# Rescheduling of the attention script and the second feed-forward product: factor transposes, gate finishing, split sigmoid, tile bank order, query squares, last form

A Trainium2 kernel in raw Bass, reviewed for correctness before it was run.

## The reference

~~~python
import jax, jax.numpy as jnp
from jax import lax
import numpy as np
D_MODEL = 1024
BATCH = 1
SEQ = 512
DEPTH = 1
HEAD_DIM = 64
DSA_HEADS = 8
DSA_LATENT = 128
IDX_HEADS = 8
IDX_DIM = 32
DSA_TOPK_MAX = 256
NSA_HEADS = 8
NSA_KV_HEADS = 2
NSA_GROUP = NSA_HEADS // NSA_KV_HEADS
CMP_LEN = 32
CMP_STRIDE = 16
CMP_HIDDEN = 128
SLC_LEN = 64
SLC_TOPN = 16
WINDOW = 512
FORCE_BONUS = 1e6
Q_BLOCK = 128
D_FF = 4 * D_MODEL
RMS_EPS = 1e-6
NEG_INF = -1e30
WIDTH_A = DSA_HEADS * HEAD_DIM
WIDTH_B = NSA_HEADS * HEAD_DIM
NSA_KV_W = NSA_KV_HEADS * HEAD_DIM
COL_SIZES = (WIDTH_A, DSA_LATENT, IDX_HEADS * IDX_DIM, IDX_DIM, IDX_HEADS,
             WIDTH_B, 6 * NSA_KV_W, 3 * NSA_HEADS, 2 * D_MODEL)
D_IN = WIDTH_A + DSA_LATENT + IDX_HEADS * IDX_DIM + IDX_DIM + IDX_HEADS + WIDTH_B + 6 * NSA_KV_W + 3 * NSA_HEADS + 2 * D_MODEL
kernel_name = "hybrid_dsa_nsa_gated_block"
def rms_norm(x, g):
    xf = x.astype(jnp.float32)
    y = xf * lax.rsqrt(jnp.mean(xf * xf, axis=-1, keepdims=True) + RMS_EPS)
    return (y * g.astype(jnp.float32)).astype(x.dtype)
def alibi_slopes(n_heads):
    return jnp.asarray(2.0 ** (-8.0 * np.arange(1, n_heads + 1) / n_heads), dtype=jnp.float32)
def masked_softmax(s, valid):
    p = jax.nn.softmax(jnp.where(valid, s, NEG_INF), axis=-1)
    return jnp.where(valid, p, 0.0)
def split_cols(a, sizes):
    out, start = [], 0
    for n in sizes:
        out.append(a[..., start:start + n])
        start += n
    return out
def to_blocks(a, nb):
    return a.reshape((a.shape[0], nb, Q_BLOCK) + a.shape[2:]).swapaxes(0, 1)
def from_blocks(a):
    a = a.swapaxes(0, 1)
    return a.reshape((a.shape[0], a.shape[1] * a.shape[2]) + a.shape[3:])
def dsa_mixer(q, c_kv, q_idx, k_idx, w_idx, g_q, g_k, g_lat, w_uk, w_uv):
    B, S = q.shape[0], q.shape[1]
    nb = S // Q_BLOCK
    topk = min(DSA_TOPK_MAX, S // 4)
    c = rms_norm(c_kv, g_lat)
    k = rms_norm(c @ w_uk, g_k)
    v = c @ w_uv
    q = rms_norm(q, g_q)
    w_idx = w_idx * (IDX_HEADS ** -0.5 * IDX_DIM ** -0.5)
    slopes = alibi_slopes(DSA_HEADS)
    bi = jnp.arange(B)[:, None, None]
    s_pos = jnp.arange(S)
    def block(args):
        qb, qib, wb, start = args
        t = start + jnp.arange(Q_BLOCK)
        logits = jnp.einsum('bthd,bsd->bths', qib, k_idx).astype(jnp.float32)
        score = jnp.einsum('bths,bth->bts', jax.nn.relu(logits), wb.astype(jnp.float32))
        score = jnp.where((s_pos[None, :] <= t[:, None])[None], score, -jnp.inf)
        _, idx = lax.top_k(score, topk)
        ks = k[bi, idx]
        vs = v[bi, idx]
        dist = (t[None, :, None] - idx).astype(jnp.float32)
        s = jnp.einsum('bthd,btkd->bthk', qb, ks).astype(jnp.float32) * (HEAD_DIM ** -0.5)
        s = s - slopes[None, None, :, None] * dist[:, :, None, :]
        p = masked_softmax(s, (dist >= 0)[:, :, None, :])
        return jnp.einsum('bthk,btkd->bthd', p.astype(vs.dtype), vs)
    starts = jnp.arange(nb, dtype=jnp.int32) * Q_BLOCK
    out = lax.map(block, (to_blocks(q, nb), to_blocks(q_idx, nb), to_blocks(w_idx, nb), starts))
    return from_blocks(out).reshape(B, S, WIDTH_A)
def nsa_mixer(q, kv, gates, g_q, g_kc, g_ks, g_kw, pe_cmp, phi_k1, phi_k2, phi_v1, phi_v2):
    B, S = q.shape[0], q.shape[1]
    KH, G, dh = NSA_KV_HEADS, NSA_GROUP, HEAD_DIM
    nb = S // Q_BLOCK
    scale = dh ** -0.5
    q = rms_norm(q.reshape(B, S, KH, G, dh), g_q)
    k_c, v_c, k_s, v_s, k_w, v_w = [a.reshape(B, S, KH, dh) for a in split_cols(kv, (NSA_KV_W,) * 6)]
    k_s = rms_norm(k_s, g_ks)
    k_w = rms_norm(k_w, g_kw)
    slopes = alibi_slopes(NSA_HEADS).reshape(KH, G)
    pos = jnp.arange(S)
    n_cmp = (S - CMP_LEN) // CMP_STRIDE + 1
    cmp_start = jnp.arange(n_cmp) * CMP_STRIDE
    blk_pos = cmp_start[:, None] + jnp.arange(CMP_LEN)[None, :]
    def compress(a, w1, w2):
        blocks = a[:, blk_pos] + pe_cmp[None, None, :, None, :]
        blocks = blocks.transpose(0, 1, 3, 2, 4).reshape(B, n_cmp, KH, CMP_LEN * dh)
        return jax.nn.gelu(blocks @ w1) @ w2
    kc = rms_norm(compress(k_c, phi_k1, phi_k2), g_kc)
    vc = compress(v_c, phi_v1, phi_v2)
    valid_c = (cmp_start + CMP_LEN - 1)[None, :] <= pos[:, None]
    s_c = jnp.einsum('bsgqd,bcgd->bsgqc', q, kc).astype(jnp.float32) * scale
    p_c = masked_softmax(s_c, valid_c[None, :, None, None, :])
    o_cmp = jnp.einsum('bsgqc,bcgd->bsgqd', p_c.astype(vc.dtype), vc)
    n_slc = S // SLC_LEN
    slc_start = jnp.arange(n_slc) * SLC_LEN
    overlap = ((cmp_start[:, None] < slc_start[None, :] + SLC_LEN)
               & (cmp_start[:, None] + CMP_LEN > slc_start[None, :])).astype(jnp.float32)
    imp = jnp.einsum('bsgqc,cj->bsgj', p_c, overlap)
    cur = pos // SLC_LEN
    blk = jnp.arange(n_slc)
    future = blk[None, :] > cur[:, None]
    forced = (blk[None, :] == 0) | (blk[None, :] == cur[:, None]) | (blk[None, :] == cur[:, None] - 1)
    imp = jnp.where(future[None, :, None, :], -jnp.inf,
                    imp + jnp.where(forced, FORCE_BONUS, 0.0)[None, :, None, :])
    n_top = min(SLC_TOPN, n_slc)
    _, sel = lax.top_k(imp, n_top)
    kb = k_s.reshape(B, n_slc, SLC_LEN, KH, dh).transpose(0, 3, 1, 2, 4)
    vb = v_s.reshape(B, n_slc, SLC_LEN, KH, dh).transpose(0, 3, 1, 2, 4)
    kw_pad = jnp.pad(k_w, ((0, 0), (WINDOW, 0), (0, 0), (0, 0)))
    vw_pad = jnp.pad(v_w, ((0, 0), (WINDOW, 0), (0, 0), (0, 0)))
    bi = jnp.arange(B)[:, None, None, None]
    gi = jnp.arange(KH)[None, None, :, None]
    win_len = WINDOW + Q_BLOCK
    def block(args):
        qb, selb, start = args
        t = start + jnp.arange(Q_BLOCK)
        ks = kb[bi, gi, selb]
        vs = vb[bi, gi, selb]
        kpos = selb[..., None] * SLC_LEN + jnp.arange(SLC_LEN)
        dist = (t[None, :, None, None, None] - kpos).astype(jnp.float32)
        s = jnp.einsum('btgqd,btgnld->btgqnl', qb, ks).astype(jnp.float32) * scale
        s = s - slopes[None, None, :, :, None, None] * dist[:, :, :, None]
        s = s.reshape(B, Q_BLOCK, KH, G, n_top * SLC_LEN)
        valid = (dist >= 0).reshape(B, Q_BLOCK, KH, 1, n_top * SLC_LEN)
        p = masked_softmax(s, valid).reshape(B, Q_BLOCK, KH, G, n_top, SLC_LEN)
        o_slc = jnp.einsum('btgqnl,btgnld->btgqd', p.astype(vs.dtype), vs)
        kw = lax.dynamic_slice_in_dim(kw_pad, start, win_len, axis=1)
        vw = lax.dynamic_slice_in_dim(vw_pad, start, win_len, axis=1)
        wpos = start - WINDOW + jnp.arange(win_len)
        wd = t[:, None] - wpos[None, :]
        wvalid = (wd >= 0) & (wd < WINDOW) & (wpos[None, :] >= 0)
        s_w = jnp.einsum('btgqd,bsgd->btgqs', qb, kw).astype(jnp.float32) * scale
        s_w = s_w - slopes[None, None, :, :, None] * wd.astype(jnp.float32)[None, :, None, None, :]
        p_w = masked_softmax(s_w, wvalid[None, :, None, None, :])
        o_win = jnp.einsum('btgqs,bsgd->btgqd', p_w.astype(vw.dtype), vw)
        return o_slc, o_win
    starts = jnp.arange(nb, dtype=jnp.int32) * Q_BLOCK
    o_slc, o_win = lax.map(block, (to_blocks(q, nb), to_blocks(sel, nb), starts))
    o_slc = from_blocks(o_slc)
    o_win = from_blocks(o_win)
    g = jax.nn.sigmoid(gates.reshape(B, S, KH, G, 3))
    o = g[..., 0:1] * o_cmp + g[..., 1:2] * o_slc + g[..., 2:3] * o_win
    return o.reshape(B, S, WIDTH_B)
def setup_inputs(seed: int = 0) -> dict:
    key = jax.random.key(seed)
    ks = jax.random.split(key, 24)
    f32 = jnp.float32
    L, dh = DEPTH, HEAD_DIM
    def nrm(k, shape, scale):
        return jax.random.normal(k, shape, f32) * scale
    def gain(k, n):
        return 1.0 + 0.05 * jax.random.normal(k, (DEPTH, n), f32)
    return {
        "x": nrm(ks[0], (BATCH, SEQ, D_MODEL), 1.0),
        "g_mix": gain(ks[1], D_MODEL),
        "w_in": nrm(ks[2], (L, D_MODEL, D_IN), D_MODEL ** -0.5),
        "g_q_a": gain(ks[3], dh),
        "g_k_a": gain(ks[4], dh),
        "g_lat_a": gain(ks[5], DSA_LATENT),
        "w_uk_a": nrm(ks[6], (L, DSA_LATENT, dh), DSA_LATENT ** -0.5),
        "w_uv_a": nrm(ks[7], (L, DSA_LATENT, dh), DSA_LATENT ** -0.5),
        "g_q_b": gain(ks[8], dh),
        "g_kc_b": gain(ks[9], dh),
        "g_ks_b": gain(ks[10], dh),
        "g_kw_b": gain(ks[11], dh),
        "pe_cmp_b": nrm(ks[12], (L, CMP_LEN, dh), 0.1),
        "phi_k1_b": nrm(ks[13], (L, CMP_LEN * dh, CMP_HIDDEN), (CMP_LEN * dh) ** -0.5),
        "phi_k2_b": nrm(ks[14], (L, CMP_HIDDEN, dh), CMP_HIDDEN ** -0.5),
        "phi_v1_b": nrm(ks[15], (L, CMP_LEN * dh, CMP_HIDDEN), (CMP_LEN * dh) ** -0.5),
        "phi_v2_b": nrm(ks[16], (L, CMP_HIDDEN, dh), CMP_HIDDEN ** -0.5),
        "w_up_a": nrm(ks[17], (L, WIDTH_A, D_MODEL), WIDTH_A ** -0.5),
        "w_up_b": nrm(ks[18], (L, WIDTH_B, D_MODEL), WIDTH_B ** -0.5),
        "w_out": nrm(ks[19], (L, D_MODEL, D_MODEL), D_MODEL ** -0.5),
        "g_mlp": gain(ks[20], D_MODEL),
        "w_ff1": nrm(ks[21], (L, D_MODEL, D_FF), D_MODEL ** -0.5),
        "w_ff2": nrm(ks[22], (L, D_FF, D_MODEL), D_FF ** -0.5),
    }
def reference(x, g_mix, w_in, g_q_a, g_k_a, g_lat_a, w_uk_a, w_uv_a, g_q_b, g_kc_b, g_ks_b, g_kw_b,
              pe_cmp_b, phi_k1_b, phi_k2_b, phi_v1_b, phi_v2_b, w_up_a, w_up_b, w_out, g_mlp, w_ff1, w_ff2):
    B, S = x.shape[0], x.shape[1]
    for l in range(DEPTH):
        h = rms_norm(x, g_mix[l])
        proj = h @ w_in[l]
        q_a, c_a, qi_a, ki_a, wi_a, q_b, kv_b, gate_b, gate_m = split_cols(proj, COL_SIZES)
        o_a = dsa_mixer(q_a.reshape(B, S, DSA_HEADS, HEAD_DIM), c_a,
                        qi_a.reshape(B, S, IDX_HEADS, IDX_DIM), ki_a, wi_a,
                        g_q_a[l], g_k_a[l], g_lat_a[l], w_uk_a[l], w_uv_a[l])
        o_b = nsa_mixer(q_b, kv_b, gate_b, g_q_b[l], g_kc_b[l], g_ks_b[l], g_kw_b[l],
                        pe_cmp_b[l], phi_k1_b[l], phi_k2_b[l], phi_v1_b[l], phi_v2_b[l])
        gate_a_m, gate_b_m = split_cols(gate_m, (D_MODEL, D_MODEL))
        merged = jax.nn.sigmoid(gate_a_m) * (o_a @ w_up_a[l]) + jax.nn.sigmoid(gate_b_m) * (o_b @ w_up_b[l])
        x = x + merged @ w_out[l]
        h2 = rms_norm(x, g_mlp[l])
        x = x + jnp.square(jax.nn.relu(h2 @ w_ff1[l])) @ w_ff2[l]
    return x
_drawn_inputs = setup_inputs
def setup_inputs(seed=0):
    import zlib
    import numpy as np
    out = dict(_drawn_inputs(seed))
    spreads = {}
    factors = {'g_q_a': 5.941,
     'g_k_a': 7.701,
     'g_lat_a': 3.301,
     'g_q_b': 8.0,
     'g_kc_b': 23.464,
     'g_ks_b': 8.0,
     'g_kw_b': 8.0,
     'pe_cmp_b': 3.113}
    for name, (base, spread) in spreads.items():
        noise = np.random.default_rng([zlib.crc32(name.encode()), seed]).standard_normal(out[name].shape)
        drawn = base * np.exp(spread * noise) if base else spread * noise
        out[name] = __import__('jax').numpy.asarray(drawn.astype(out[name].dtype))
    for name, factor in factors.items():
        out[name] = (out[name] * factor).astype(out[name].dtype)
    return out
~~~

## The kernel before

This version passed the check below.

Parts that the change does not touch are left out, as marked.

~~~python
from contextlib import ExitStack
import concourse.bass as bass
from concourse import mybir
F32 = mybir.dt.float32
F32R = mybir.dt.float32r
ALU = mybir.AluOpType
ACT = mybir.ActivationFunctionType
AX = mybir.AxisListType
P = 128
BANK = 512
SLC_LEN, SLC_TOPN, WINDOW, TOPK_MAX = 64, 16, 512, 256
CMP_LEN, CMP_STRIDE = 32, 16
EPS = 1e-6
MASKED = 1e33
FUTURE = -3.0e38
TAKEN = -3.4e38
S, D, DH, LAT = 512, 1024, 64, 128
H, KH, IH, ID = 8, 2, 8, 32
G = H // KH
WA = WB = H * DH
KVW = KH * DH
FF, HID = 4 * D, 128
TT, KT = S // P, D // P
Q_A = 0
IDX = WA
Q_B = IDX + LAT + IH * ID + ID + IH
KV = Q_B + WB
GATE_M = KV + 6 * KVW + 3 * H
C_IDX, C_KV1, C_QB, C_KV2 = range(4)
PROJ = [(IDX, Q_B - IDX), (KV, 3 * KVW), (Q_B, WB), (KV + 3 * KVW, 3 * KVW + 3 * H)]
SLOT = 1024
SLOTS = 4
AHEAD = SLOTS - 1
PARTS = 2
SINGLE = 16
QUADS = range(SINGLE // 4, FF // (4 * P))
STEPS = [(half, quad) for half in range(2) for quad in QUADS]
FORMS_PLAIN = {3: 8, 5: 9, 6: 10, 8: 11, 9: 12, 11: 13, 12: 14, 14: 15}
Y_ADDED_AT = {1: [0], 2: [2, 3], 5: [4], 6: [6]}
def panel_list():
    panels = []
    for c0, n in PROJ:
        panels += [("w_in", k, 2, c0, n) for k in range(0, KT, 2)]
    def gates(m):
        return [("w_in", 0, KT, GATE_M + m * D + i * P, P) for i in range(KT)]
    panels += gates(1)
    for half in range(2):
        panels += [("w_in", k, KT // 2, Q_A + half * 2 * P, 2 * P) for k in (0, KT // 2)]
    panels += gates(0)
    for w in ("w_up_b", "w_up_a"):
        panels += [(w, 0, 4, i * 2 * P, 2 * P) for i in range(4)]
    panels += [("w_out", 0, KT, i * P, P) for i in range(KT)]
    panels += [("w_ff1", 0, KT, i * P, P) for i in range(FF // P)]
    panels += [("w_ff2", i, 1, 0, D) for i in range(SINGLE)]
    for half, quad in STEPS:
        panels += [("w_ff2", 4 * quad, 4, half * 4 * P + m * 2 * P, 2 * P) for m in range(2)]
    return panels
R_GMLP, R_LAT = 0, KT
R_QA, R_KA, R_QB, R_KS, R_KW, R_KC = range(KT + 1, KT + 7)
R_PE = KT + 7
R_PX = R_PE + CMP_LEN // 2
NG = R_PX + CMP_LEN // 2
XG = S + 8
FILL = ([0, 2, 1, 5, 3, 2, 3, 4], [3, 2, 2, 5, 0, 1, 1, 3], [0, 3, 0, 0, 1, 2, 1, 2], [2, 1, 5, 0, 1, 2, 0, 3],
        [3, 0, 3, 0, 0, 4, 2, 4], [2, 0, 4, 0, 0, 2, 2, 3], [3, 0, 4, 0, 2, 3, 1, 3], [4, 3, 0, 0, 3, 1, 4, 0],
        [2, 2, 2, 3, 5, 1, 3, 3], [2, 1, 4, 0, 2, 0, 1, 1], [0, 1, 6, 0, 0, 4, 0, 3], [2, 3, 0, 0, 0, 2, 2, 0],
        [1, 3, 0, 1])
TOPK_ROUNDS = ([0, 1, 0, 0, 0, 1, 1, 0], [1, 2, 2, 3, 0, 1, 1, 0], [0, 2, 1, 0, 0, 0, 0, 0],
               [2, 0, 2, 1, 0, 0, 1, 0], [2, 0, 2, 1, 0, 0, 0, 0], [1, 0, 2, 0, 0, 0, 0, 0],
               [0, 0, 2, 0, 0, 0, 1, 0], [1, 0, 0, 1, 1, 0, 2, 0], [1, 0, 2, 1, 1, 0, 0, 0],
               [0, 1, 1, 0, 0, 0, 0, 0], [1, 1, 0, 0, 0, 1, 0, 0], [0, 0, 0, 0, 0, 0, 0, 0])
TAIL = 1
CMP_AT = 20
QA_PLACES = 52, 53, 55, 56, 60, 62, 64, 68
OB_PLACES, OA_PLACES = (70, 80, 81, 82), (85, 95, 96)
WARM = 8
PLAIN = 2
GELU_IN, GELU_CUBE = 0.7978845608028654, 0.044715
class Banks:
    def __init__(self):
        self.uses = [0] * 8
        self.at = {}
    def use(self, key, bank):
        self.uses[bank] += 1
        self.at[key] = (bank, self.uses[bank])
    def __getitem__(self, key):
        return self.at[key]
def hybrid_layer(nc, xT, x, panels_w, gains_w, small_w, phi1_w, out):
    NCMP = (S - CMP_LEN) // CMP_STRIDE + 1
    CP = NCMP + 1
    TOPK = min(TOPK_MAX, S // 4)
    assert S == BANK and KT == 8 and TT == 4 and H == 8 and DH == 64 and LAT == P and HID == P and CP == 32
    assert min(SLC_TOPN, S // SLC_LEN) == S // SLC_LEN and WINDOW >= S and TOPK == P and WA == WB == 4 * P
    panels = panel_list()
    size = [k * n for _, _, k, _, n in panels]
    assert max(size) == SLOT
    start_of = [P * sum(size[:p]) for p in range(len(panels))]
    first = {}
    for p, panel in enumerate(panels):
        first.setdefault(panel[0], p)
    OUT0, FF1, FF2 = first["w_out"], first["w_ff1"], first["w_ff2"]
    NFF = FF // P
    tiles = []
    p = 4 * len(PROJ)
    def gate_tiles(m, p):
        tiles.extend(("gate", m, i, p + i, KT, 0) for i in range(KT))
# ... lines 107 to 116 left out
    last_panel = [t[3] + (t[0] == "qa") for t in tiles]
    tile_at = {tile[:3]: t for t, tile in enumerate(tiles)}
    SLC, WIN, DSA = range(3)
    units = [(br, tt, h) for br in (SLC, WIN, DSA) for tt in range(TT) for h in range(H)]
    NU = len(units)
    T_LAG, PV_LAG = 3, 4
    PROBS = T_LAG + 1
    TAKEN_AT = H + PV_LAG
    RELUS = 4
    pool_panels = range(4 * len(PROJ) + 1, tiles[tile_at["up", 0, 0]][3])
    script = []
    def step(*what):
        script.append(what)
    atoms = [(t, k) for t, tile in enumerate(tiles) for k in range(tile[4])]
    UP_A_ATOM = min(i for i, (t, _) in enumerate(atoms) if t == tile_at[("up", 0, 0)])
    next_atom = 0
    SPLIT0 = 4 * len(PROJ) + 1
    parts, half_split = [], []
    next_split = SPLIT0
    def split_until(p):
        nonlocal next_split
        while next_split <= p:
            parts.extend((next_split, i) for i in range(PARTS))
            next_split += 1
    split_until(SPLIT0 + 1)
    def round_next():
        step("round", *parts[0])
        half_split.append(parts.pop(0))
    late = {0: [("qb_hi",)], 1: [("kw_sq",)], 2: [("kw_sum",), ("kc",), ("gate_b",)], 3: [("kc_copy",), ("gate_fin",)], 4: [("kc_sq",)],
            5: [("kc_sum",)], 6: [("kwT",)], 9: [("kw_copy",)], 11: [("kcT",)]}
    early = {1: [("qb_low",)], 4: [("kw_dup",)], 7: [("kw_low",), ("kc_dup",)], 12: [("kc_low",)]}
    def at_unit(u, *what, at=late):
        at.setdefault(u, []).append(what)
    for ti in range(NU // H):
        at_unit(ti * H + 9, "inv", ti, at=early)
        at_unit(ti * H + 10, "fac", ti)
    for tt in range(TT):
        s0 = tt * H + CMP_AT
        at_unit(s0, "cmpS", tt)
        for i, kind in enumerate(("cmp_soft", "cmp_exp", "cmp_norm")):
            at_unit(s0 + 1 + i, kind, tt, at=early)
        at_unit(s0 + 4, "cmpPT", tt)
        at_unit(s0 + 5, "cmpO", tt)
        at_unit(s0 + 6, "cmp_add", tt, at=early)
    QA_ORDER = [(0, 0), (1, 0), (2, 0), (0, 1), (3, 0), (1, 1), (2, 1), (3, 1)]
    for (tt, half), u in zip(QA_ORDER, QA_PLACES):
        assert u >= (TT + tt) * H + (half + 1) * G
        at_unit(u - 2, "qa_scale", half, tt)
        at_unit(u, "qaT", tt, half)
        at_unit(u + 1, "qa_low", tt, half, at=early)
    for m, places in ((1, OB_PLACES), (0, OA_PLACES)):
        for tt, u in enumerate(places):
            at_unit(u, "oT_hi", m, tt, at=early)
            at_unit(u + 1, "oT_low", m, tt, at=early)
    qa_done = {}
    def fill(n, until=UP_A_ATOM, now=None):
        nonlocal next_atom
        for _ in range(min(n, until - next_atom)):
            t, k = atoms[next_atom]
            next_atom += 1
            while parts and parts[0][0] <= last_panel[t]:
                round_next()
            while half_split and half_split[0][0] <= last_panel[t]:
                step("split", *half_split.pop(0))
            if now is None and k % 2:
                if half_split:
                    step("split", *half_split.pop(0))
                if parts:
                    round_next()
            step("tile", t, k)
            what, m, i = tiles[t][:3]
            done = k == tiles[t][4] - 1
            if what == "qa" and done:
                at_unit(now + 1, "qa_sum", m, i)
                qa_done[m, i] = now
            if what == "up" and done:
                if now is None:
                    step("mix", t)
                else:
                    at_unit(now + 1, "mix", t)
            if done and (t + 1 == len(tiles) or tiles[t + 1][3] != tiles[t][3]):
                split_until(last_panel[t] + AHEAD)
    SIGMOID_B = 2 * TT * H + 2
    rounds = [(tt, k) for tt in range(1, TT) for k in range(TOPK // 8)]
    unit_of_step = {}
    for u in range(NU + PV_LAG):
        br, tt = min(u // (TT * H), 2), u // H % TT
        ready = len(half_split)
        if u < NU:
            step("qk", u)
        if 0 <= u - T_LAG < NU:
            step("pT", u - T_LAG)
        if u < NU:
            step("exp", u)
        if u >= TAKEN_AT and (u - TAKEN_AT) % H == 0:
            step("close", (u - TAKEN_AT) // H)
        for what in early.pop(u, []):
            step(*what)
        for _ in range(ready):
            step("split", *half_split.pop(0))
        if parts:
            round_next()
        for _ in range(TOPK_ROUNDS[u // H][u % H] if u < NU else 0):
            step("topk", *rounds.pop(0))
        n = FILL[u // H][u % H]
        fill(n - 1, now=u)
        for what in late.pop(u, []):
            unit_of_step[what] = u
            step(*what)
        if u == SIGMOID_B:
            step("sigmoid", 1)
        fill(min(n, 1), now=u)
        if u >= PV_LAG and (u - PV_LAG) % G == G - 1:
            n = (u - PV_LAG) // G
            if n // 2 % TT > 1:
                step("pv", n)
            elif n % 2:
                step("pv", n - 1)
                step("pv", n)
    step("close", NU // H - 1)
    step("oT_hi", 0, TT - 1)
    step("oT_low", 0, TT - 1)
    step("sigmoid", 0)
    last_mix = late.pop(NU + PV_LAG, [])
    assert not late and not early and not rounds and all(what[0] == "mix" for what in last_mix)
    assert all(qa_done[half, tt] + 2 <= unit_of_step["qa_scale", half, tt] for tt, half in QA_ORDER)
    for what in last_mix:
        step(*what)
    fill(TAIL)
    fill(len(atoms))
    fill(len(atoms), len(atoms))
    while parts or half_split:
        if half_split:
            step("split", *half_split.pop(0))
        if parts:
            round_next()
    assert next_split == OUT0 + AHEAD
    FF1_BANKS = 7
    B_SS = 7
    PAIRS = (NFF - PLAIN) // 2
    assert FF1 % SLOTS == 0 and FF2 % SLOTS == 0 and PLAIN == 2 and PAIRS % 2
    Y_ORDER = [4, 5, 6, 7, 0, 1, 2, 3]
    assert SINGLE % SLOTS == 0
    NSTEPS = PAIRS + len(STEPS)
    opens = [quad == QUADS[0] for _, quad in STEPS]
    closes = [quad == QUADS[-1] for _, quad in STEPS]
    U_AT = len(QUADS) + 1
    left_open = [sum(not closes[i] for i in range(m + 1)) for m in range(len(STEPS))]
    bank = Banks()
    def use_set(prefix, s, count=4):
        for i in range(count):
            bank.use((*prefix, i), 4 * s + i % 4)
    use_set(("proj", C_IDX), 0)
    use_set(("proj", C_KV1), 1)
    INDEX_HALVES = [(tt, half) for tt in range(1, TT) for half in range(2)]
    for i, what in enumerate(["c", "ki"] + INDEX_HALVES):
        bank.use(("T_idx", what), i % 4)
    use_set(("proj", C_QB), 0)
    use_set(("proj", C_KV2), 0)
    INDEX_UNITS = [(tt, h) for tt in range(1, TT) for h in range(IH)]
    side = [("index", u) for u in range(8)] + ["kv_a"] + [("index", u) for u in range(8, 16)]
    side += ["ksT"] + [("index", u) for u in range(16, 24)] + [("cmpT", t) for t in range(2)] + ["rbc", "kaT"]
    side += ["hidden"] + [("qbT", tt, half) for tt in range(2) for half in range(2)]
    for i, key in enumerate(side):
        bank.use(key, 4 + i % 4)
    for key, b in (("gelT", 4), (("qbT", 2, 0), 7), (("qbT", 2, 1), 6), (("qbT", 3, 0), 4), (("qbT", 3, 1), 5)):
        bank.use(key, b)
    rings = {"S": (0, 1), "O": (2, 3), "PT": (4, 5), "tile": (6, 7)}
    turn = dict.fromkeys(rings, 0)
    def use_ring(ring, key):
        bank.use(key, rings[ring][turn[ring] % 2])
        turn[ring] += 1
    for kind, *a in script:
        if kind == "qk":
            use_ring("S", ("S", a[0]))
        elif kind in ("cmpS", "cmpPT", "cmpO", "kc", "kcT", "kwT", "qaT", "fac"):
            ti = max((unit_of_step[(kind, *a)] - TAKEN_AT - 1) // H, -1)
            bank.use((kind, *a), rings["O"][ti % 2])
        elif kind == "pT":
            use_ring("PT", ("PT", a[0]))
        elif kind == "pv" and a[0] % 2 == 0:
            use_ring("O", ("O", a[0] // 2))
        elif kind == "tile" and a[1] == 0:
            use_ring("tile", ("tile", a[0]))
    for i in range(KT):
        bank.use(("out", i), i % FF1_BANKS)
# ... lines 303 to 315 left out
    rounded += [("qbT", tt, half) for tt in range(TT) for half in range(2) for _ in range(2)]
    rounded += [(kind, *a) for kind, *a in script if kind in ("kcT", "kwT", "qaT")
                for _ in range(1 if kind == "kcT" else 2)]
    QA_TURN = {(half, tt): n for n, (tt, half) in enumerate(QA_ORDER)}
    ROUNDED = {key: i + 1 for i, key in enumerate(rounded)}
    QUERIES = {key: n for n, key in enumerate(key for key in dict.fromkeys(rounded) if key[0] in ("qbT", "qaT"))}
    released = {}
    n_used = 0
    for c in range(len(PROJ)):
        for i in range(3):
            n_used += 1
            released[4 * c + i] = ("used", n_used)
        released[4 * c + 3] = ("full", ("proj", c, TT - 1))
    for t, tile in enumerate(tiles):
        for p in range(tile[3], last_panel[t] + 1):
            released[p] = ("full", ("tile", t))
    for i in range(KT):
        released[OUT0 + i] = ("full", ("out", i))
# ... lines 334 to 340 left out
    released[FF2 + SINGLE - 1] = ("full", ("y", Y_ORDER[-1]))
    for m in range(len(STEPS)):
        released[FF2 + SINGLE + 2 * m] = ("product", (PAIRS + m, 1))
        released[FF2 + SINGLE + 2 * m + 1] = ("product", (PAIRS + m, 6))
    with ExitStack() as ctx:
        def sem(name):
            return ctx.enter_context(nc.semaphore(name))
        psum = ctx.enter_context(nc.psum_tensor("psum", [P, 8, BANK], F32))
# ... lines 349 to 354 left out
        K = 1024
# ... lines 356 to 383 left out
        NORMS = {}
# ... lines 385 to 408 left out
        Z = small + 4 * K
# ... lines 410 to 642 left out
        def wait_probT_free(eng, u):
            n = u // G
            before = n - (2, 3, 3, 4, 3, 2, 2, 2)[n % 8]
            if before >= 0:
                wait_pv(eng, before)
        def panel_part(p, part):
            n = size[p]
            if part is None:
# ... lines 651 to 674 left out
        HI_ORDER = [2, 3, 0, 1]
# ... lines 676 to 739 left out
        CONSTS_ALL = 3 + 1 + 2 * H + 2 + 1
        @block.gpsimd
        def _(pool):
# ... lines 743 to 801 left out
            for kind, *a in script:
# ... lines 803 to 817 left out
                elif kind == "inv":
                    ti, = a
                    br, tt, _ = units[ti * H]
                    pool.wait_ge(inv_done, ti + 1)
                    if ti:
                        wait_drained(pool, ("O", ti - 1))
                    inv = row_inv[:, ti * H:(ti + 1) * H, None].to_broadcast([P, H, DH])
                    dst = fac[:, :, :].rearrange("p k (a d) -> p (k a) d", d=DH)
# ... lines 826 to 830 left out
                elif kind == "split" and a[0] in pool_panels:
                    p, part = a
                    cols, _ = panel_part(p, part)
                    pool.wait_ge(hi_done, PARTS * p + part + 1)
                    nc.gpsimd.tensor_tensor(w_lo[:, p % SLOTS, cols], stage[:, p % SLOTS, cols],
                                            w_hi[:, p % SLOTS, cols].bitcast(F32), ALU.subtract)\
                        .then_inc(pool_split_done, 1)
                elif kind == "tile" and tiles[a[0]][0] == "gate" and a[1] == KT - 1:
                    _, m, i = tiles[a[0]][:3]
                    wait_drained(pool, ("tile", a[0]))
                    gi = merge[m][i][:, :]
                    nc.gpsimd.tensor_tensor(gi, gi, rstd_bc[:, :], ALU.mult).then_inc(gate_scaled, 1)
# ... lines 843 to 864 left out
        def _(se):
            link = chained(se, act_chain)
            def copy(dst, src, scale=1.0):
                return nc.scalar.activation(dst, src, ACT.Copy, scale=scale)
            def round_panel(p, part=None):
                if p < SLOTS:
                    se.wait_ge(first_loaded[PARTS * p + part], 16)
                else:
                    se.wait_ge(stage_loaded[p % SLOTS], 16 * (p // SLOTS))
# ... lines 874 to 923 left out
            def round_T(key, dst, gain=None, bank_key=None):
                ps = wait_full(se, bank_key or key)
                if len(dst.shape) == 3:
                    ps = ps[:, 0:dst.shape[1] * P].rearrange("p (k t) -> p k t", t=P)
                else:
                    ps = ps[:, 0:dst.shape[1]]
                scale = 1.0 if gain is None else gains[:, gain:gain + 1]
                copy(dst, ps, scale).then_inc(high_done, 1)
            def round_keys(key, dst, gain):
# ... lines 933 to 936 left out
            def dup_keys(n, key, hi, lo):
                se.wait_ge(high_done, ROUNDED[key])
                se.wait_ge(group_low, n + 1)
                wait_drained(se, key)
                for part in (hi, lo):
                    for g in range(KH):
                        copy(part[(1 - g) * DH:(2 - g) * DH, g, :], part[g * DH:(g + 1) * DH, g, :].bitcast(F32))\
                            .then_inc(keys_duped, 1)
            def round_qi(tt, half):
# ... lines 946 to 971 left out
                relu_unit(u)
            ps = wait_full(se, "kv_a")
            drained(copy(kv_a[:, :, :], ps.rearrange("p (t n) -> p t n", t=TT)), "kv_a")
            wait_drained(se, "kv_a")
            squares("ka", kv_a[:, :, 0:DH], square[:, 0:TT * DH].rearrange("p (t n) -> p t n", t=TT))
            round_panel(11)
            for u in range(8, 16):
                relu_unit(u)
            round_keys("ksT", ks_hi, R_KS)
            round_panel(12)
            for u in range(16, 24):
                relu_unit(u)
            dup_keys(0, "ksT", ks_hi, ks_lo)
            round_panel(13)
            i, _ = NORMS["ka"]
            se.wait_ge(norm_summed, i)
            for tt in range(TT):
                drain_rows(("proj", C_QB, tt), p_q[:, tt, :], H * DH, tt)
                wait_drained(se, ("proj", C_QB, tt))
                nc.scalar.activation(square[:, tt * S:(tt + 1) * S], p_q[:, tt, :], ACT.Square)\
                    .then_inc(norm_squared, 1)
            round_panel(14)
            ps = wait_full(se, "rbc")
            drained(copy(rstd_bc[:, :], ps), "rbc")
            round_T("kaT", ka_hi[:, :], R_KA)
            round_panel(15)
            def drain_tok(key, dst, tt):
                n = dst.shape[1]
                ps = wait_full(se, key)[:, 0:n * P].rearrange("p (k t) -> p k t", k=n)
                drained(copy(dst[:, :, tt * P:(tt + 1) * P], ps), key)
            def round_q(name, tt, half, gain):
                ps = wait_full(se, (name, tt, half))[:, 0:2 * P].rearrange("p (k t) -> p k t", t=P)
                for odd in range(2):
                    rows = slice(odd * DH, (odd + 1) * DH)
                    copy(q_st[half][rows, odd::2, tt * P:(tt + 1) * P], ps[rows], gains[rows, gain:gain + 1])\
                        .then_inc(high_done, 1)
            def round_qb(tt, halves=range(2)):
# ... lines 1009 to 1024 left out
            for kind, *a in script:
# ... lines 1026 to 1033 left out
                elif kind == "pT" and drains_probT(a[0]) == "scalar":
                    u, = a
                    w = (units[u][1] + 1) * P
                    ps = wait_full(se, ("PT", u))
                    wait_probT_free(se, u)
                    drained(copy(probT_of(u), ps[:, 0:w].rearrange("p (j t) -> p j t", t=P)), ("PT", u))
                elif kind == "fac":
                    ti, = a
                    ps = wait_full(se, ("fac", ti))
                    drained(copy(fac[:, :, :], ps.rearrange("p (k t) -> p k t", k=4)), ("fac", ti))
                elif kind == "qaT":
                    round_q("qaT", *a, R_QA)
                elif kind == "qb_hi":
                    round_q("qbT", TT - 1, 1, R_QB)
                elif kind == "cmp_exp":
# ... lines 1049 to 1053 left out
                elif kind == "oT_hi":
# ... lines 1055 to 1062 left out
                    copy(oT_hi[m][:, :, tt * P:(tt + 1) * P], src).then_inc(oT_hi_done, 1)
                elif kind == "kc_sq":
                    wait_drained(se, ("kc",))
                    squares("kc", kc[:, :], square_late[0:CP * KH, 0:DH])
                elif kind == "kw_sq":
                    wait_drained(se, ("proj", C_KV2, TT - 1))
                    squares("kw", p_kv2[:, :, KVW:2 * KVW], square_late[:, :].rearrange("p (t n) -> p t n", t=TT))
                elif kind == "gate_b":
                    nc.scalar.activation(gate_b[:, :, :], p_kv2[:, :, 3 * KVW:], ACT.Exp, scale=-1.0)\
                        .then_inc(ev["gate_exp"], 1)
                elif kind == "kcT":
                    ps = wait_full(se, ("kcT",))[:, 0:KH * CP].rearrange("p (g c) -> p g c", g=KH)
                    copy(kc_st[:, :, 0, :], ps, gains[:, R_KC:R_KC + 1]).then_inc(high_done, 1)
                elif kind == "kw_copy":
                    dup_keys(1, ("kwT",), kw_hi, kw_lo)
                elif kind == "kwT":
                    round_keys(("kwT",), kw_hi, R_KW)
                elif kind == "sigmoid":
                    m, = a
                    for i in range(KT):
                        se.wait_ge(gate_scaled, gate_order(tile_at[("gate", m, i)]) + 1)
                        gi = merge[m][i][:, :]
                        nc.scalar.activation(gi, gi, ACT.Sigmoid).then_inc(sigmoids, 1)
                elif kind == "round":
                    round_panel(*a)
                elif kind == "tile":
                    t, k = a
                    what, m, i, _, nk, _ = tiles[t]
                    if k == nk - 1 and what == "gate":
                        ps = wait_full(se, ("tile", t))
                        drained(copy(merge[m][i][:, :], ps), ("tile", t))
                    elif k == nk - 1 and what == "qa":
                        q = p_q[:, i, m * 2 * P:(m + 1) * 2 * P]
                        drain_rows(("tile", t), q, 2 * P, i)
                        wait_drained(se, ("tile", t))
                        squares(f"qa{m}{i}", q, square_late[:, 0:2 * P])
                    elif k == nk - 1 and m == 0:
                        se.wait_ge(mixed, i + 1)
# ... lines 1101 to 1203 left out
            square_pair(PAIRS - 1)
            def round_forms(i):
                se.wait_ge(act_scaled, i - SINGLE // 2 + 1)
                wait_form_free(se, i)
# ... lines 1208 to 1215 left out
                    se.wait_ge(u_added, 2 * half)
                ps = wait_full(se, ("y", half, 0))
                copy(pass_u[:, 0, :], ps).then_inc(first_taken, 1)
            for q in range(AHEAD, SINGLE):
                round_panel(FF2 + q)
                round_act(q)
                if q in FORMS_PLAIN:
                    round_forms(FORMS_PLAIN[q])
            round_first(PAIRS)
            round_s12(PAIRS)
            round_s34(PAIRS)
            for m, (half, _) in enumerate(STEPS):
                n = PAIRS + m
                round_last(n)
                if closes[m]:
                    take_first(half)
                if n + 1 < NSTEPS:
                    round_first(n + 1)
                if n + 1 < NSTEPS:
                    round_s12(n + 1)
                    round_s34(n + 1)
        @block.vector
        def _(ve):
            link = chained(ve, dve_chain)
            tt_op = nc.vector.tensor_tensor
            def split_panel(p, part=None):
                cols, count = panel_part(p, part)
                first = PARTS * (p - paired_before(p))
                ve.wait_ge(hi_done, first + (PARTS if part is None else part + 1))
                tt_op(w_lo[:, p % SLOTS, cols], stage[:, p % SLOTS, cols], hi_place(p)[:, cols].bitcast(F32),
                      ALU.subtract)\
                    .then_inc(split_done, count)
            def norm_sum(name, n, squared):
                i, cols = NORMS[name]
                rows = squared.shape[0]
                ve.wait_ge(norm_squared, i)
                link(nc.vector.tensor_reduce(nss[0:rows, cols], squared.rearrange("p (a n) -> p a n", n=n),
# ... lines 1253 to 1255 left out
            def rstd_of(name):
                i, cols = NORMS[name]
                ve.wait_ge(norm_rstd, i)
                return nrstd[0:CP * KH if name == "kc" else P, cols]
            def split_x(k):
                ve.wait_ge(h_hi_done, k + 1)
# ... lines 1262 to 1281 left out
            def low_T(key, hi, dst, gain=None, bank_key=None, rows=slice(0, P)):
                ps = wait_full(ve, bank_key or key)[rows]
                ve.wait_ge(high_done, ROUNDED[key])
                hi, dst = hi[rows], dst[rows]
                if len(dst.shape) == 3:
                    ps = ps[:, 0:dst.shape[1] * P].rearrange("p (k t) -> p k t", t=P)
                else:
                    ps = ps[:, 0:dst.shape[1]]
                if gain is None:
                    return tt_op(dst, ps, hi.bitcast(F32), ALU.subtract)
                return nc.vector.scalar_tensor_tensor(out=dst, in0=ps, scalar=gains[rows, gain:gain + 1],
# ... lines 1293 to 1417 left out
            for kind, *a in script:
                if kind == "qk":
# ... lines 1420 to 1423 left out
                    if s >= PROBS:
                        wait_full(ve, ("PT", s - PROBS))
                    if tt == 0:
                        first = probs[s % PROBS][:, P:2 * P]
# ... lines 1428 to 1448 left out
                elif kind == "pT" and drains_probT(a[0]) == "vector":
                    u, = a
                    w = (units[u][1] + 1) * P
                    ps = wait_full(ve, ("PT", u))
                    wait_probT_free(ve, u)
                    drained(nc.vector.tensor_copy(probT_of(u), ps[:, 0:w].rearrange("p (j t) -> p j t", t=P)),
                            ("PT", u))
                elif kind == "kc_copy":
                    ps = wait_full(ve, ("kc",))
                    for i in range(G):
                        rows = slice(i * CP, (i + 1) * CP)
# ... lines 1460 to 1472 left out
                elif kind == "kc_dup":
                    r = rstd_of("kc")
                    link(nc.vector.tensor_scalar(kc_dup[:, 0, :], kc[:, :], r, None, ALU.mult))
                    nc.vector.tensor_scalar(kc_dup[:, 1, :], kc[:, :], r, None, ALU.mult).then_inc(ev["kc_dup"], 1)
                elif kind == "kc_low":
                    ps = wait_full(ve, ("kcT",))[:, 0:KH * CP].rearrange("p (g c) -> p g c", g=KH)
                    ve.wait_ge(high_done, ROUNDED[("kcT",)])
                    drained(nc.vector.scalar_tensor_tensor(out=kc_st[:, :, 1, :], in0=ps, scalar=gains[:, R_KC:R_KC + 1],
                                                           in1=kc_st[:, :, 0, :].bitcast(F32), op0=ALU.mult,
# ... lines 1482 to 1518 left out
                elif kind == "inv":
                    ti, = a
                    ve.wait_ge(exp_done, (ti + 1) * H)
                    heads = slice(ti * H, (ti + 1) * H)
                    nc.vector.reciprocal(row_inv[:, heads], row_sum[:, heads]).then_inc(inv_done, 1)
                elif kind == "close":
                    ti, = a
                    br, tt, _ = units[ti * H]
                    wait_drained(ve, ("fac", ti))
                    ps = wait_full(ve, ("O", ti)).rearrange("p (k t) -> p k t", k=4)
                    if br == WIN:
                        link(tt_op(ps, ps, fac[:, :, :], ALU.mult))
# ... lines 1531 to 1537 left out
                    drained(ins, ("O", ti))
                    wait_drained(ve, ("O", ti))
                elif kind == "oT_low":
                    m, tt = a
# ... lines 1542 to 1548 left out
                elif kind == "mix":
                    t, = a
                    _, m, i = tiles[t][:3]
                    gi = merge[m][i][:, :]
                    ps = wait_full(ve, ("tile", t))
                    ve.wait_ge(sigmoids, i + 1 if m else KT + i + 1)
                    drained(tt_op(gi, gi, ps, ALU.mult), ("tile", t))
                    wait_drained(ve, ("tile", t))
                    if m == 0:
                        tt_op(gi, gi, merge[1][i][:, :], ALU.add).then_inc(mixed, 1)
# ... lines 1559 to 1680 left out
            def sum_s34(n):
# ... lines 1682 to 1685 left out
                tt_op(s[:, 3, :], a12, s[:, 1, :], ALU.subtract).then_inc(s34_done, 1)
            def scale_pair(i):
                ve.wait_ge(squared, 2 * i + 2)
                a = act[:, 2 * i:2 * i + 2, :]
                tt_op(a, a, rstd_bc[:, None, :].to_broadcast([P, 2, S]), ALU.mult).then_inc(act_scaled, 1)
            def sum_forms(i):
                ve.wait_ge(act_scaled, form_of(i) + 1)
                wait_form_free(ve, i)
# ... lines 1694 to 1699 left out
                tt_op(t[:, 3, :], flat[:, 1, 0:half_s], t[:, 1, :], ALU.subtract).then_inc(forms_summed, 1)
            def low_forms(i):
                ve.wait_ge(forms_summed, form_of(i) + 1)
                ve.wait_ge(form_b_hi, 2 * form_of(i) + 2)
# ... lines 1704 to 1769 left out
            for q in range(AHEAD, SINGLE):
                if q > AHEAD:
                    split_act(q - 1)
                split_panel(FF2 + q)
                if q - 1 in FORMS_PLAIN:
                    low_forms(FORMS_PLAIN[q - 1])
                if q in FORMS_PLAIN:
                    i = FORMS_PLAIN[q]
                    scale_pair(i)
                    sum_forms(i)
            split_act(SINGLE - 1)
            sum_s12(PAIRS)
            sum_s34(PAIRS)
            low_first(PAIRS)
            for i in range(3):
                scale_y(i)
            low_s(PAIRS, 0)
            for i in range(3, 6):
                scale_y(i)
            low_s(PAIRS, 1)
            for i in range(6, 8):
                scale_y(i)
            for m, (half, _) in enumerate(STEPS):
                n = PAIRS + m
                low_last(n)
                if m and closes[m - 1]:
                    add_lasts(0)
                if closes[m]:
                    add_first(half)
                if n + 1 < NSTEPS:
                    sum_s12(n + 1)
                    sum_s34(n + 1)
                if n + 1 < NSTEPS:
                    low_first(n + 1)
                if closes[m]:
                    add_next(half)
                    if half == 0:
                        add_fourth(0)
                if n + 1 < NSTEPS:
                    low_s(n + 1, 0)
                    low_s(n + 1, 1)
                if m == U_AT:
                    add_u(0)
                for b in Y_ADDED_AT.get(m, []):
                    add_y(b)
            add_u(1)
            ve.wait_ge(u_added, 4)
            add_fourth(1)
            add_lasts(1)
        @block.tensor
        def _(te):
            mm = nc.tensor.matmul
            def open_bank(key):
# ... lines 1823 to 1968 left out
            for kind, *a in script:
# ... lines 1970 to 1993 left out
                elif kind == "pv":
# ... lines 1995 to 2001 left out
                    for u in range(n * G, (n + 1) * G):
                        wait_drained(te, ("PT", u))
                    dst = psum[:, bank[("O", n // 2)][0], half * 2 * P:(half + 1) * 2 * P]
                    place, j0 = probT_place(n)
# ... lines 2006 to 2017 left out
                elif kind == "fac":
                    ti, = a
                    te.wait_ge(fac_spread, ti + 1)
                    transposes(("fac", ti), [fac[:, k, :] for k in range(4)])
                elif kind == "kc":
# ... lines 2023 to 2042 left out
                elif kind == "cmpS":
                    tt, = a
                    if tt == 0:
                        wait_drained(te, ("kcT",))
                    dst = open_bank(("cmpS", tt))
                    for h in range(H):
# ... lines 2049 to 2057 left out
                elif kind == "cmpO":
                    tt, = a
                    wait_drained(te, ("cmpPT", tt))
                    wait_drained(te, ("kc",))
                    dst = open_bank(("cmpO", tt))
                    for k in range(4):
# ... lines 2064 to 2222 left out
def kernel(**inputs):
# ... lines 2224 to 2250 left out
    args = [nc.dram_tensor(n, a.shape, mybir.dt.from_np(a.dtype), kind="ExternalInput").ap()
            for n, a in arrays.items()]
    out = nc.dram_tensor("out_xT", (D, S), mybir.dt.float32, kind="ExternalOutput").ap()
# ... lines 2254 to 2257 left out
~~~

## The change

The change moves work off busy moments without altering the arithmetic. Two of the normalisation-factor transposes run one unit later, and gate finishing moves from unit 3 to unit 6. The second sigmoid batch is split so that the first merged tiles need not wait for all eight gates, and the tile ring starts on the bank that frees first. ScalarE drains all four query blocks before squaring them, and the last feed-forward form moves from the single-panel phase into the first paired step.

~~~diff
--- before.py
+++ after.py
@@ -34,9 +34,10 @@
 PARTS = 2
 SINGLE = 16
 QUADS = range(SINGLE // 4, FF // (4 * P))
 STEPS = [(half, quad) for half in range(2) for quad in QUADS]
-FORMS_PLAIN = {3: 8, 5: 9, 6: 10, 8: 11, 9: 12, 11: 13, 12: 14, 14: 15}
+FORMS_PLAIN = {3: 8, 5: 9, 6: 10, 8: 11, 9: 12, 11: 13, 13: 14}
+FORMS_STEP = {0: 15}
 Y_ADDED_AT = {1: [0], 2: [2, 3], 5: [4], 6: [6]}
 def panel_list():
     panels = []
     for c0, n in PROJ:
@@ -72,8 +73,9 @@
 TAIL = 1
 CMP_AT = 20
 QA_PLACES = 52, 53, 55, 56, 60, 62, 64, 68
 OB_PLACES, OA_PLACES = (70, 80, 81, 82), (85, 95, 96)
+FAC_LATER = 0, 4
 WARM = 8
 PLAIN = 2
 GELU_IN, GELU_CUBE = 0.7978845608028654, 0.044715
 class Banks:
@@ -141,16 +143,16 @@
     split_until(SPLIT0 + 1)
     def round_next():
         step("round", *parts[0])
         half_split.append(parts.pop(0))
-    late = {0: [("qb_hi",)], 1: [("kw_sq",)], 2: [("kw_sum",), ("kc",), ("gate_b",)], 3: [("kc_copy",), ("gate_fin",)], 4: [("kc_sq",)],
-            5: [("kc_sum",)], 6: [("kwT",)], 9: [("kw_copy",)], 11: [("kcT",)]}
+    late = {0: [("qb_hi",)], 1: [("kw_sq",)], 2: [("kw_sum",), ("kc",), ("gate_b",)], 3: [("kc_copy",)], 4: [("kc_sq",)],
+            5: [("kc_sum",)], 6: [("kwT",), ("gate_fin",)], 9: [("kw_copy",)], 11: [("kcT",)]}
     early = {1: [("qb_low",)], 4: [("kw_dup",)], 7: [("kw_low",), ("kc_dup",)], 12: [("kc_low",)]}
     def at_unit(u, *what, at=late):
         at.setdefault(u, []).append(what)
     for ti in range(NU // H):
         at_unit(ti * H + 9, "inv", ti, at=early)
-        at_unit(ti * H + 10, "fac", ti)
+        at_unit(ti * H + (11 if ti in FAC_LATER else 10), "fac", ti)
     for tt in range(TT):
         s0 = tt * H + CMP_AT
         at_unit(s0, "cmpS", tt)
         for i, kind in enumerate(("cmp_soft", "cmp_exp", "cmp_norm")):
@@ -223,9 +225,9 @@
         for what in late.pop(u, []):
             unit_of_step[what] = u
             step(*what)
         if u == SIGMOID_B:
-            step("sigmoid", 1)
+            step("sigmoid", 1, None)
         fill(min(n, 1), now=u)
         if u >= PV_LAG and (u - PV_LAG) % G == G - 1:
             n = (u - PV_LAG) // G
             if n // 2 % TT > 1:
@@ -235,16 +237,18 @@
                 step("pv", n)
     step("close", NU // H - 1)
     step("oT_hi", 0, TT - 1)
     step("oT_low", 0, TT - 1)
-    step("sigmoid", 0)
+    step("sigmoid", 0, 0)
     last_mix = late.pop(NU + PV_LAG, [])
     assert not late and not early and not rounds and all(what[0] == "mix" for what in last_mix)
     assert all(qa_done[half, tt] + 2 <= unit_of_step["qa_scale", half, tt] for tt, half in QA_ORDER)
     for what in last_mix:
         step(*what)
     fill(TAIL)
     fill(len(atoms))
+    fill(8, len(atoms))
+    step("sigmoid", 0, 1)
     fill(len(atoms), len(atoms))
     while parts or half_split:
         if half_split:
             step("split", *half_split.pop(0))
@@ -280,9 +284,9 @@
     for i, key in enumerate(side):
         bank.use(key, 4 + i % 4)
     for key, b in (("gelT", 4), (("qbT", 2, 0), 7), (("qbT", 2, 1), 6), (("qbT", 3, 0), 4), (("qbT", 3, 1), 5)):
         bank.use(key, b)
-    rings = {"S": (0, 1), "O": (2, 3), "PT": (4, 5), "tile": (6, 7)}
+    rings = {"S": (0, 1), "O": (2, 3), "PT": (4, 5), "tile": (7, 6)}
     turn = dict.fromkeys(rings, 0)
     def use_ring(ring, key):
         bank.use(key, rings[ring][turn[ring] % 2])
         turn[ring] += 1
@@ -986,8 +990,9 @@
             i, _ = NORMS["ka"]
             se.wait_ge(norm_summed, i)
             for tt in range(TT):
                 drain_rows(("proj", C_QB, tt), p_q[:, tt, :], H * DH, tt)
+            for tt in range(TT):
                 wait_drained(se, ("proj", C_QB, tt))
                 nc.scalar.activation(square[:, tt * S:(tt + 1) * S], p_q[:, tt, :], ACT.Square)\
                     .then_inc(norm_squared, 1)
             round_panel(14)
@@ -1077,10 +1082,10 @@
                     dup_keys(1, ("kwT",), kw_hi, kw_lo)
                 elif kind == "kwT":
                     round_keys(("kwT",), kw_hi, R_KW)
                 elif kind == "sigmoid":
-                    m, = a
-                    for i in range(KT):
+                    m, part = a
+                    for i in range(KT) if part is None else range(part * KT // 2, (part + 1) * KT // 2):
                         se.wait_ge(gate_scaled, gate_order(tile_at[("gate", m, i)]) + 1)
                         gi = merge[m][i][:, :]
                         nc.scalar.activation(gi, gi, ACT.Sigmoid).then_inc(sigmoids, 1)
                 elif kind == "round":
@@ -1230,8 +1235,10 @@
                 if closes[m]:
                     take_first(half)
                 if n + 1 < NSTEPS:
                     round_first(n + 1)
+                if m in FORMS_STEP:
+                    round_forms(FORMS_STEP[m])
                 if n + 1 < NSTEPS:
                     round_s12(n + 1)
                     round_s34(n + 1)
         @block.vector
@@ -1791,8 +1798,10 @@
                 scale_y(i)
             for m, (half, _) in enumerate(STEPS):
                 n = PAIRS + m
                 low_last(n)
+                if m - 1 in FORMS_STEP:
+                    low_forms(FORMS_STEP[m - 1])
                 if m and closes[m - 1]:
                     add_lasts(0)
                 if closes[m]:
                     add_first(half)
@@ -1800,8 +1809,12 @@
                     sum_s12(n + 1)
                     sum_s34(n + 1)
                 if n + 1 < NSTEPS:
                     low_first(n + 1)
+                if m in FORMS_STEP:
+                    i = FORMS_STEP[m]
+                    scale_pair(i)
+                    sum_forms(i)
                 if closes[m]:
                     add_next(half)
                     if half == 0:
                         add_fourth(0)
~~~

## The check

The check is the build for the chip, then a run in the instruction-level simulator with its race detector on. The run must end, and the outputs must be finite and agree with the reference within bounds. The ways it can end:

A. it passes
B. a data race: two accesses to the same memory (SBUF, PSUM or DRAM) that nothing orders, a PSUM bank conflict among them
C. a semaphore race: a wait that different increments can meet, or an increment or clear that is not ordered with a wait and can change what the wait sees
D. deadlock or hang: instructions wait on each other for ever, whether the build finds the cycle, the simulator stops, or the run times out
E. NaN or inf turns up in an output or on the way
F. wrong values: finite, but they differ from the reference by more than the check allows
G. a read of memory that was never written or still holds another tile's data, or an access out of bounds
H. the build refuses the kernel: no space, an operand or instruction that the hardware rules do not allow, or a check of the builder such as low-precision accumulation
I. the chip stops the program with an error

## The review, before the run

**Factor transposes, `FAC_LATER = 0, 4` (least trusted).**
These steps share the O-ring banks with `kc`, `kwT`, `kcT` and the compressed-branch steps. The bank comes from `ti = max((unit_of_step[(kind, *a)] - TAKEN_AT - 1) // H, -1)` with `TAKEN_AT = 12`.

For `ti = 4`, `fac` moves from unit 42 to 43.
- (43-13)//8 = 3, so it stays in bank 3.
- `O(3)` closed at 36, `cmpO(2)` is drained by `cmp_add` at early 42, `cmpS(3)` comes at 44, and `O(5)` opens at 51.
- `close(4)` is at 44. This move is safe and even gains slack.

For `ti = 0`, `fac` moves from unit 10 to 11, where `late` already holds `11: [("kcT",)]`.
- `at_unit` appends, so unit 11 runs `kcT` first and then `fac 0`.
- Both give (11-13)//8 = -1, so both use `rings["O"][1]`, bank 3, with `kcT` as the immediately preceding use.
- The PE can open bank 3 for `fac 0` only when `kcT` is drained. The body of `open_bank` is not shown. Without that wait, the transposes would overwrite `kcT` under its readers.

ScalarE's `kcT` step only does `.then_inc(high_done, 1)`. The drain is in VectorE's `kc_low`, at `early` 12.

Within unit 12 the script order is `qk 12`, `pT 9`, `exp 12`, `close 0`, then the early steps including `kc_low`. VectorE must therefore pass `close 0` before it reaches `kc_low`, and `close` begins with `wait_drained(ve, ("fac", ti))`. The cycle is:
- VectorE `close 0` waits for ScalarE's drain of `fac 0`.
- That drain waits for the PE's `fac 0` transposes.
- Those wait for bank 3, that is, for the drain of `kcT`.
- That drain is `kc_low`, which follows `close 0` on VectorE.

There are two more ties. `close 0` also needs `("O", 0)` full, and the PE issues `pv 0` and `pv 1` at the end of unit 11, behind the stuck `fac 0`. The PE also issues `qk 12` behind it, and VectorE has its own `qk` branch to pass before `kc_low`.

The old order had `fac 0` at unit 10, drained by ScalarE in the same unit, before `kcT` took the bank. No line of the diff moves `kc_low` or puts `fac` ahead of `kcT`.

**Split sigmoid.**
`sigmoids` counts 8, then 12, then 16. `fill(8, len(atoms))` covers two four-atom up tiles, whose mixes need `KT + i + 1` = 9 and 10, both at most 12. ScalarE's `mixed` waits for tiles 0 and 1 therefore clear before the second half. Later mixes wait for 11 to 16. Safe.

**Tile ring (7, 6).**
`qbT(2,0)` is on 7 and `qbT(2,1)` on 6, so the swap follows their order. Forty tiles leave the last one on bank 6, which `("out", 6)` reuses. The `Banks` counts follow the script automatically. Safe.

**`gate_fin` at unit 6.**
It stays after `gate_b` at unit 2 and before the first `inv` at 9 and the compressed steps from 20. Safe as far as the shown code goes.

**Query squares.**
Drain order and the number and order of `norm_squared` increments are unchanged. Each square still follows `wait_drained` for its block. The four drains free banks 0–3 earlier. Safe.

**Form 15.**
- VectorE runs `low_first(16)`, then `scale_pair(15)` and `sum_forms(15)`. ScalarE runs `round_first(16)`, then `round_forms(15)`, then the s-rounds.
- `low_forms(15)` follows `low_last` at m = 1.
- Pairs 14 and 15 belong to quad 7, step 3 of the first half, so the product is ready in time.
- `act_scaled` increments keep their order.
- The scratch reuse in `wait_form_free` is not shown, so a small doubt remains.

**Numerics, shapes and dtypes.**
No operation or shape changes. A failure would come from ordering.

Chances: A 5, B 3, C 1, D 87, E 0.5, F 1.5, G 1, H 0.5, I 0.5.
Forecast: D

## The result

The version deadlocked.

~~~text
DeadlockException: Deadlock detected!
simulate(): machine quiescent with 35 timeline(s) still parked — deadlock:
  core 0 I-1258: parked on SemWait { wait: SyncWait { sync_type: semaphore, id: 103, ant_name: Some("bank_full3"), wait_mode: sem_ge_imm, wait_value: Some(9), wait_reg: None }, receive_overhead_ns: 8 }
  core 0 I-1260: parked on DeviceAcquire { device: Engine { engine: Activation, component: WAIT_STAGE }, role: OTHER, parts: DeviceParts { mask: 65535, mode: 0 } }
  core 0 I-1262: parked on DeviceAcquire { device: Engine { engine: Activation, component: WAIT_STAGE }, role: OTHER, parts: DeviceParts { mask: 65535, mode: 0 } }
  core 0 I-1264: parked on DeviceAcquire { device: Engine { engine: Activation, component: WAIT_STAGE }, role: OTHER, parts: DeviceParts { mask: 65535, mode: 0 } }
  core 0 I-1266: parked on DeviceAcquire { device: Engine { engine: Activation, component: WAIT_STAGE }, role: OTHER, parts: DeviceParts { mask: 65535, mode: 0 } }
  core 0 I-1268: parked on DeviceAcquire { device: Engine { engine: Activation, component: WAIT_STAGE }, role: OTHER, parts: DeviceParts { mask: 65535, mode: 0 } }
  core 0 I-1270: parked on DeviceAcquire { device: Engine { engine: Activation, component: WAIT_STAGE }, role: OTHER, parts: DeviceParts { mask: 65535, mode: 0 } }
  core 0 I-1272: parked on DeviceAcquire { device: Engine { engine: Activation, component: WAIT_STAGE }, role: OTHER, parts: DeviceParts { mask: 65535, mode: 0 } }
  core 0 I-1274: parked on DeviceAcquire { device: Engine { engine: Activation, component: WAIT_STAGE }, role: OTHER, parts: DeviceParts { mask: 65535, mode: 0 } }
  core 0 I-1276: parked on DeviceAcquire { device: Engine { engine: Activation, component: ISSUE_QUEUE }, role: OTHER, parts: DeviceParts { mask: 65535, mode: 0 } }
  core 0 I-283: parked on SemWait { wait: SyncWait { sync_type: semaphore, id: 106, ant_name: Some("bank_full6"), wait_mode: sem_ge_imm, wait_value: Some(13), wait_reg: None }, receive_overhead_ns: 0 }
  core 0 I-2925: parked on SemWait { wait: SyncWait { sync_type: semaphore, id: 100, ant_name: Some("bank_full0"), wait_mode: sem_ge_imm, wait_value: Some(12), wait_reg: None }, receive_overhead_ns: 11 }
  core 0 I-5589: parked on DeviceAcquire { device: Engine { engine: PE, component: WAIT_STAGE }, role: OTHER, parts: DeviceParts { mask: 65535, mode: 0 } }
  core 0 I-5589: parked on SemWait { wait: SyncWait { sync_type: semaphore, id: 111, ant_name: Some("bank_drained3"), wait_mode: sem_ge_imm, wait_value: Some(8), wait_reg: None }, receive_overhead_ns: 29 }
[cut]
~~~

## The repair

A later version passed the same check. Against the failing version:

~~~diff
--- before.py
+++ after.py
@@ -145,19 +145,19 @@
         step("round", *parts[0])
         half_split.append(parts.pop(0))
     late = {0: [("qb_hi",)], 1: [("kw_sq",)], 2: [("kw_sum",), ("kc",), ("gate_b",)], 3: [("kc_copy",)], 4: [("kc_sq",)],
             5: [("kc_sum",)], 6: [("kwT",), ("gate_fin",)], 9: [("kw_copy",)], 11: [("kcT",)]}
     early = {1: [("qb_low",)], 4: [("kw_dup",)], 7: [("kw_low",), ("kc_dup",)], 12: [("kc_low",)]}
     def at_unit(u, *what, at=late):
         at.setdefault(u, []).append(what)
     for ti in range(NU // H):
         at_unit(ti * H + 9, "inv", ti, at=early)
-        at_unit(ti * H + (11 if ti in FAC_LATER else 10), "fac", ti)
+        late.setdefault(ti * H + (11 if ti in FAC_LATER else 10), []).insert(0, ("fac", ti))
     for tt in range(TT):
         s0 = tt * H + CMP_AT
         at_unit(s0, "cmpS", tt)
         for i, kind in enumerate(("cmp_soft", "cmp_exp", "cmp_norm")):
             at_unit(s0 + 1 + i, kind, tt, at=early)
         at_unit(s0 + 4, "cmpPT", tt)
         at_unit(s0 + 5, "cmpO", tt)
         at_unit(s0 + 6, "cmp_add", tt, at=early)
     QA_ORDER = [(0, 0), (1, 0), (2, 0), (0, 1), (3, 0), (1, 1), (2, 1), (3, 1)]
~~~

## Why

**The fault.** With `FAC_LATER = 0, 4`, the line `at_unit(ti * H + (11 if ti in FAC_LATER else 10), "fac", ti)` moves `fac 0` from unit 10 to unit 11. The `late` table already holds `11: [("kcT",)]`, and `at_unit` appends. The script for unit 11 therefore has `kcT` first and `fac 0` second.

**The bank.** Both steps get (11-13)//8 = -1, which is `rings["O"][1]`, bank 3. Its uses in order are:
- 1: the first projection set.
- 2 and 3: two of the eight `T_idx` items.
- 4 and 5: the `C_QB` and `C_KV2` sets.
- 6: `kc`. 7: `kwT`. 8: `kcT`. 9: `fac 0`.

**The waits in code order.**
- The PE runs `kcT`, then `fac 0`. I-5589 is parked on `bank_drained3` at 8, which is the drain of `kcT`. This also settles what the hidden `open_bank` waits for.
- ScalarE's `kcT` step only increments `high_done`. Its next bank-3 step, `fac 0`, waits for use 9, and I-1258 is parked on `bank_full3` at 9.
- VectorE drains `kcT` in `kc_low`, an early step of unit 12. Before it stand `qk 12` and then `close 0`.
- `qk 12` on the PE comes after `fac 0`. In bank 0, use 12 is S(12): five earlier uses, then units 0, 2, …, 12. I-2925 is parked on `bank_full0` at 12, which fits VectorE stopped at `qk 12`.
- Even past that point, `close 0` opens with `wait_drained(ve, ("fac", ti))`, which needs the ScalarE copy that is parked.

The cycle is: the PE waits for VectorE's `kc_low`, and VectorE is held before it by results that the PE issues only after `fac 0`.

The wait on `bank_full6` at 13 is a victim. Use 13 of bank 6 is tile 3. If the first tiles are the eight-atom gates, its last atom is number 32. The script has issued 31 atoms before the late steps of unit 11 and issues that one after them.

**The repair.** `late.setdefault(...).insert(0, ("fac", ti))` puts `fac 0` ahead of `kcT` in unit 11. When this loop runs, unit 11 is the only one of the affected units whose list is not empty, so the order changes nowhere else.

Now `fac 0` is use 8. For the bank it waits for the drain of `kwT`, which by its name belongs to `kw_low` at unit 7 (that step's code is left out); its `fac_spread` wait is as before. ScalarE drains `fac 0` itself, then `kcT` takes use 9. `close 0` can pass and `kc_low` follows. Before the change the two uses had this same order. The cycle is removed, not hidden; no wait was dropped.

The moved `gate_fin`, the split sigmoid, the (7, 6) tile ring, the query squares, the last form and the move of `fac 4` to unit 43 all stay in the version that passed. They have nothing to do with this failure.

**Not settled.** The tool text is cut and does not name the engine of I-2925 or I-283. The assignments above come from the counts. VectorE's own wait in `qk` is left out of the listing.

## On a chip

Yes, by the code the same cycle of semaphore waits would hang the chip, since each engine's steps follow program order and no wait in the cycle can be met. The Trainium skill's "Debugging Trainium Hangs" page names unsatisfiable semaphore waits as a cause of kernel hangs, reported after a timeout as `NRT_TIMEOUT` or status 1204. Not run on a chip.

## The review in hindsight

The review found the fault and chose the right letter. The deciding step was to ask what already sat in unit 11: "`at_unit` appends, so unit 11 runs `kcT` first and then `fac 0`". It then computed bank 3 for both and looked for the step that drains `kcT`. Finding that drain in `kc_low`, after `close 0` on the same engine, closed the cycle.

The open point in that argument was the hidden body of `open_bank`. The parked wait on `bank_drained3` at 8 confirms the assumption.

The review put `close 0` at the centre and listed `qk 12` as a further tie. The wait on `bank_full0` at 12 suggests that VectorE stopped already at `qk 12`. The cycle runs through the same `kc_low` either way. Counting the uses of bank 3 would have given the exact values 8 and 9 beforehand.

The other parts of the change that it called safe are all present in the version that passed.

## What to carry to other kernels

When a step moves in a static schedule, list what is already in its new slot and find which goes first, especially if the two take the same PSUM bank. For the step that now precedes it in that bank, find the engine and place of the drain, and check that nothing in front of the drain needs the moved step. Include work queued behind the moved step on its own engine: here that was the score matmuls of the next unit. Where the bank semaphores count one per use, as here, counting the uses of the bank gives the semaphore values at which such a cycle stops.
